# A change to a kernel

A Trainium2 kernel in raw Bass. Each change is traced through the code before it is run; then its result is given, and at the end why.

## The inputs

From the reference program:

~~~python
D_MODEL = 1024
BATCH = 1
SEQ = 256
DEPTH = 2
DEC_BATCH = 1
DEC_SEQ = 1024
PAST_LEN = 512
GRID_W = 64
HEAD_DIM = 64
NA_HEADS = 4
NA_KH = 8
NA_KW = 16
DIFF_HEADS = 4
DIFF_QK_DIM = 32
DIFF_V_DIM = 2 * DIFF_QK_DIM
FNET_GROUPS = 4
FNET_GROUP_DIM = 64
SWA_HEADS = 4
SWA_KV_HEADS = 2
SWA_WINDOW = 128
D_FF = 4 * D_MODEL
Q_BLOCK = 128
ROPE_BASE = 10000.0
NORM_EPS = 1e-6
NEG_INF = -1e30
NA_WIDTH = NA_HEADS * HEAD_DIM
DIFF_QK_WIDTH = DIFF_HEADS * 2 * DIFF_QK_DIM
DIFF_WIDTH = DIFF_HEADS * DIFF_V_DIM
FNET_WIDTH = FNET_GROUPS * FNET_GROUP_DIM
SWA_WIDTH = SWA_HEADS * HEAD_DIM
SWA_KV_WIDTH = SWA_KV_HEADS * HEAD_DIM
MIX_WIDTH = NA_WIDTH + DIFF_WIDTH + FNET_WIDTH + SWA_WIDTH
IN_WIDTH = 3 * NA_WIDTH + 2 * DIFF_QK_WIDTH + DIFF_WIDTH + FNET_WIDTH + SWA_WIDTH + 2 * SWA_KV_WIDTH
kernel_name = 'hybrid_diffusion_prefix_trunk_step'
~~~

The reference program's inputs, by name, type and shape:

~~~text
x_prompt: float32 [1, 256, 1024]
x_sample: float32 [1, 1024, 1024]
cache_na_k: float32 [1, 2, 512, 4, 64]
cache_na_v: float32 [1, 2, 512, 4, 64]
cache_diff_k: float32 [1, 2, 512, 4, 64]
cache_diff_v: float32 [1, 2, 512, 4, 64]
cache_swa_k: float32 [1, 2, 512, 2, 64]
cache_swa_v: float32 [1, 2, 512, 2, 64]
c: float32 [1, 1024]
c_ctx: float32 [1024]
w_ada: float32 [2, 1024, 6144]
b_ada: float32 [2, 6144]
norm1_g: float32 [2, 1024]
norm2_g: float32 [2, 1024]
w_in: float32 [2, 1024, 2304]
na_rpb: float32 [2, 4, 15, 31]
diff_lq1: float32 [2, 32]
diff_lk1: float32 [2, 32]
diff_lq2: float32 [2, 32]
diff_lk2: float32 [2, 32]
diff_subln_g: float32 [2, 64]
w_fourier: float32 [2, 256, 256]
swa_sink: float32 [2, 4]
w_out: float32 [2, 1024, 1024]
w_mlp1: float32 [2, 1024, 4096]
w_mlp2: float32 [2, 4096, 1024]
final_g: float32 [1024]
~~~

## The kernel

This version passes the check below. Parts that the changes do not touch are left out, as marked.

~~~python
import math
from collections import namedtuple
from contextlib import ExitStack
import numpy as np
import concourse.bass as bass
from concourse import mybir
F32 = mybir.dt.float32
F32R = mybir.dt.float32r
ALU = mybir.AluOpType
ACT = mybir.ActivationFunctionType
AX = mybir.AxisListType
P = 128
D = 1024
# ... lines 14 to 16 left out
TOK = LAT + SEQ
KEYS = LAT + PAST + SEQ
GRID_W, NA_KH, NA_KW = 64, 8, 16
# ... lines 20 to 26 left out
CHUNKS = [(0, 512), (512, 512), (1024, 256)]
NCH = len(CHUNKS)
# ... lines 29 to 35 left out
BR, BC = 2 * NA_KH - 1, 2 * NA_KW - 1
# ... lines 37 to 63 left out
    for kind, d in enumerate((32, HD)):
# ... lines 65 to 99 left out
    for v, (kind, h2, s) in enumerate((("B", 0, 0), ("B", 0, 1), ("B", 1, 0), ("B", 1, 1),
                                       ("A", 0, 0), ("D", 0, 0), ("A", 1, 0), ("D", 1, 0))):
# ... lines 102 to 150 left out
JOBS = attention_jobs()
NJ = len(JOBS)
# ... lines 153 to 155 left out
    return len(key_steps(JOBS[j][0], JOBS[j][3]))
PIECES = sum(n_pieces(j) for j in range(NJ))
STEPS = sum(n_steps(j) for j in range(NJ))
# ... lines 159 to 165 stand in the diff
    for j in range(NJ):
        n = n_steps(j)
        out += [(j, list(range(i, min(i + 2, n)))) for i in range(0, n, 2)]
    return out
SLOTS = slots()
NS = len(SLOTS)
FIRST_SLOT = [next(s for s in range(NS) if SLOTS[s][0] == j) for j in range(NJ)] + [NS]
SLOT_OF = {STEP0[j] + i: s for s, (j, steps) in enumerate(SLOTS) for i in steps}
def piece_slots():
    need = [0] * NS
    for j in range(NJ):
        for s in range(max(FIRST_SLOT[j] - PIECE_LEAD, 0), NS):
            need[s] = max(need[s], PIECE0[j + 1])
# ... lines 179 to 192 left out
ROW_AT = [max(FIRST_SLOT[j] - ROW_LEAD, -1) for j in range(NJ)]
assert all(MAXIMA_AT[j] < ROW_AT[j] or ROW_AT[j] < 0 for j in range(NJ)) and len(set(ROW_AT)) == NJ
TAKE_AT = [FIRST_SLOT[j + 1] + 1 for j in range(NJ)]
def third(s):
    return 2 * (s % 3)
# ... lines 198 to 200 left out
def piece_banks(g):
    s = next(s for s in range(NS) if g in SLOT_PIECES[s])
    first = (third(s + 1), 7)
    rest = (third(s - 1), third(s - 1) + 1)
    return first if g == SLOT_PIECES[s][0] else rest
def sum_groups():
    gs = []
    for j, (kind, _, _, c, _) in enumerate(JOBS):
        n = n_steps(j)
        g = 2 * SUM_SLOTS if kind == "B" and c < 2 else n
# ... lines 211 to 213 left out
NSUM = len(SUMS)
SUM_FIRST = {j: g for g, (j, i0, _) in enumerate(SUMS) if i0 == 0}
SUM_LAST = {j: g for g, (j, _, i1) in enumerate(SUMS) if i1 == n_steps(j)}
# ... lines 217 to 233 stand in the diff
    last, free = {}, {}
    for what, n, x, banks in order:
        free[what, n, x] = {last[b] for b in banks if b in last}
# ... lines 237 to 239 left out
def opens_sum(s):
    j, i0, _ = SUMS[SUM_OF[s]]
    return s == STEP0[j] + i0
# ... lines 243 to 245 left out
MORE = [g for g, (_, i0, _) in enumerate(SUMS) if i0]
# ... lines 247 to 253 left out
        form, kind, what = IN_UNITS[u]
        c0, n = CHUNKS[c]
# ... lines 256 to 271 left out
    for u, (form, kind, what) in enumerate(IN_UNITS):
# ... lines 273 to 364 left out
REST_DMAS = [{"B": 0, "A": 2, "D": 3}[JOBS[v * NCH][0]] + 3 * VALUES_FIRST[v] for v in range(NV)]
# ... lines 366 to 369 left out
PAIRS = [v for v in range(NV) if JOBS[v * NCH][0] != "B"]
NAO, NAO_RING = (len(PAIRS) + 2) * NCH - 3, 2
STORED_B = (len(PAIRS) - 1) * NCH
def ring_uses(l, idx):
    return (l * NAO + idx) // NAO_RING
def ring_slot(l, idx):
    return (l * NAO + idx) % NAO_RING
def ring_total(l, s, idx=NAO):
# ... lines 378 to 388 stand in the diff
B_STORED = [sum(1 for g in GROUPS if g.get("hi", -1) % 2 == b and 0 <= g.get("hi", -1) <=
                max(x["hi"] for x in GROUPS if "hi" in x and x["kind"] == "B")) for b in range(2)]
N_USES = [sum(1 for i in range(NN) if i % 2 == b) for b in range(2)]
# ... lines 392 to 394 left out
OUT_LAST = [2 * (NU_OUT * 2 + UNITS_AT[2].index(u) + 1) for u in range(NU_OUT)]
# ... lines 396 to 429 left out
def trunk(nc, I, O):
    ctx = ExitStack()
    ctx.enter_context(nc.allow_non_contiguous_dma(reason="small vectors are laid over the partitions"))
    def sem(name):
        return ctx.enter_context(nc.semaphore(name))
# ... lines 435 to 469 left out
    zero8 = put("zero8", [P, 8])
# ... lines 471 to 473 left out
    lam_s = put("lam_s", [P, 8])
    lam_i = put("lam_i", [P, 1])
    sub_g = put("sub_g", [P, 2])
    sink_c = put("sink_c", [P, 4])
# ... lines 478 to 511 left out
    mps, off = at("mps", [P, 2, 2, 4, 4], F32, MAX0)
# ... lines 513 to 585 left out
    o_b, off = at("o_b", [P, 2, TOK], F32, off)
    o_ad, off = at("o_ad", [P, TOK], F32, off)
# ... lines 588 to 604 left out
    rden = put("rden", [P, TOK])
    p_sink = put("p_sink", [P, 512])
    sn_t = [prob[x // 2][:, x % 2] for x in range(2 * NCH - 1)] + [p_sink]
    ao_hi = [put(f"ao_hi{i}", [P, 512], F32R) for i in range(NAO_RING)]
    ao_lo = [put(f"ao_lo{i}", [P, 512], F32R) for i in range(NAO_RING)]
# ... lines 610 to 652 left out
    a_init, a_tab, identr_rdy = sem("a_init"), sem("a_tab"), sem("identr_rdy")
# ... lines 654 to 659 left out
    s1_full, s1_max, m_col, m_rowp, m_rdy = sem("s1_full"), sem("s1_max"), sem("m_col"), sem("m_rowp"), [sem(f"m_rdy{i}") for i in range(3)]
    s2_full, s2_add, p_rdy, pv_done = sem("s2_full"), sem("s2_add"), sem("p_rdy"), sem("pv_done")
    sink_p, o_mul, o_free = sem("sink_p"), sem("o_mul"), sem("o_free")
    p_add, den_full, den_ev, den_more = sem("p_add"), sem("den_full"), sem("den_ev"), sem("den_more")
# ... lines 664 to 674 stand in the diff
                                                 sem("mlo_rdy"))
    y_full, y_ev, y_out = sem("y_full"), sem("y_ev"), sem("y_out")
    def pair_index(v, c):
        return PAIRS.index(v) * NCH + c if v < NV - 1 else NAO - NCH + c
    def settle(e):
        e.sem_inc(seen, 1)
    def barrier(e, k):
        settle(e)
        e.drain().then_inc(phase, 1)
        e.wait_ge(phase, 5 * k)
        settle(e)
# ... lines 686 to 689 left out
    def load_first(e, l, x):
        q, k = head_tiles(l, 0)[x]
        for row, pq, pk in ((0, 0, 0), (32, 1, 0), (64, 0, 1)):
            e.dma_start(q[row:row + 32].bitcast(F32), s_q["B"][pq, x * 64:x * 64 + 32]).then_inc(early_in[x], 16)
            e.dma_start(k[row:row + 32].bitcast(F32), s_k["B"][pk, x * 64:x * 64 + 32]).then_inc(early_in[x], 16)
        e.dma_start(k[96:97].bitcast(F32), ones_row(KEYS)).then_inc(early_in[x], 16)
    def load_head(e, l, v):
        kind, h2, half, _, _ = JOBS[v * NCH]
        b = v % 2
        if v >= 2:
            e.wait_ge(s2_full, l * STEPS + STEP0[(v - 1) * NCH])
        S, R = head_in[b], rest_in[b]
        if kind == "B":
            for x, (q, k) in enumerate(head_tiles(l, v)):
                r0 = (2 * h2 + x) * 64 + half * 32
                for row, pq, pk in ((32 * x, 0, 0), (32 - 32 * x, 1, 0), (64, 0, 1)):
                    e.dma_start(q[row:row + 32].bitcast(F32), s_q["B"][pq, r0:r0 + 32]).then_inc(S, 16)
                    e.dma_start(k[row:row + 32].bitcast(F32), s_k["B"][pk, r0:r0 + 32]).then_inc(S, 16)
# ... lines 708 to 710 left out
        for part, q, k, sm in ((0, q1[b], k1[b], S), (1, q2[b], k2[b], R)):
            e.dma_start(q.bitcast(F32), s_q[kind][part, h2 * P:(h2 + 1) * P]).then_inc(sm, 16)
            if kind == "A":
                e.dma_start(k.bitcast(F32), s_k["A"][part, h2 * P:(h2 + 1) * P]).then_inc(sm, 16)
            else:
                for x in range(2):
                    e.dma_start(k[x * 64:(x + 1) * 64].bitcast(F32), s_k["D"][part, h2 * 64:(h2 + 1) * 64]).then_inc(sm, 16)
    def load_bias(eng, l, h2, w):
        tab, sm = ((na_q, bq_in), (na_k, bk_in))[w]
        for x in range(2):
            for half, c0, r, n in BIAS_PARTS[w]:
                eng.dma_start(tab[half * 64:half * 64 + 64, x, c0:c0 + n * GRID_W],
                              s_toe[l, 2 * h2 + x, w, :, r * GRID_W:(r + n) * GRID_W]).then_inc(sm, 16)
    def load_values(e, l, v):
        kind, h2, _, _, _ = JOBS[v * NCH]
        S, w = rest_in[v % 2], VALUES_OF[v]
        if w >= 2:
            e.wait_ge(pv_done, l * STEPS + STEP0[(v - 1) * NCH])
        c0, n = {"A": (h2 * P, P), "B": (256 + h2 * P, P), "D": (896 + h2 * HD, HD)}[kind]
# ... lines 730 to 749 left out
    def hi_unit(pool, l, n, slot, prev):
# ... lines 751 to 754 left out
        pool.tensor_scalar(w_hi[slot], stage, 1.0, 0.0, ALU.mult, ALU.add).then_inc(whi_rdy, 1)
    def lo_unit(dve, l, n, slot):
        dve.wait_ge(whi_rdy, l * U_LAYER + n + 1)
        dve.tensor_tensor(w_lo[slot], stage, w_hi[slot].bitcast(F32), ALU.subtract).then_inc(wlo_rdy, 1)
# ... lines 759 to 780 left out
        c0, n = CHUNKS[c]
# ... lines 782 to 785 left out
        c0, n = CHUNKS[c]
# ... lines 787 to 792 left out
    def add_square(pool, nn, c, x):
# ... lines 794 to 799 left out
        pool.tensor_tensor(total, total, T.sq[x % 2][:, :n], ALU.add).then_inc(n_acc, 1)
# ... lines 801 to 813 left out
        c0, n = CHUNKS[c]
# ... lines 815 to 833 left out
        c0, n = CHUNKS[c]
# ... lines 835 to 845 left out
        c0, n = CHUNKS[c]
# ... lines 847 to 867 left out
    def _(sp):
# ... lines 869 to 894 left out
        for l in range(DEPTH):
# ... lines 896 to 915 left out
            def store(g):
# ... lines 917 to 935 left out
                if g["form"] != "n":
                    s = g["hi"] % 2
                    sp.wait_ge(zlo_rdy, l * NT + g["hi"] + 1)
                    what, kind, row = g["dst"]
# ... lines 940 to 952 left out
            for g in GROUPS:
                if g["i"] == U_GROUPS[1][5] or g["i"] - 2 in CACHE_AT[:-1]:
# ... lines 955 to 958 left out
                    sp.dma_start(cache_n, cache_src[b["kind"]][0, l].rearrange("(t p) h d -> p t (h d)", p=P)[
                        :, :, b["row"]:b["row"] + P]).then_inc(cache_in, 16)
# ... lines 961 to 1021 left out
            def denominators_out(j):
                c0, n = CHUNKS[JOBS[j][3]]
                v = JOBS[j][4]
                if SUM_LAST[j] in MORE:
                    sp.wait_ge(den_more, l * len(MORE) + MORE.index(SUM_LAST[j]) + 1)
# ... lines 1027 to 1036 left out
            def reciprocals(v):
# ... lines 1038 to 1040 left out
                if v:
                    sp.wait_ge(o_mul, l * NV + v)
# ... lines 1043 to 1045 left out
            def store_out(kind, h2, c):
# ... lines 1047 to 1049 left out
                r0 = {"A": 0, "B": 256, "D": 768}[kind] + h2 * P
                sp.wait_ge(ao_l, l * NAO + i + 1)
                for part, src in ((0, ao_hi[s]), (1, ao_lo[s])):
                    sp.dma_start(s_o[part, r0:r0 + P, c0:c0 + n], src[:, :n].bitcast(F32)).then_inc(ao_out[s], 16)
                stored[0] += 1
            sp.dma_start(swa_q, I["k_swa_mask_q"]).then_inc(a_tab, 16)
            sp.dma_start(swa_k, I["k_swa_mask_k"]).then_inc(a_tab, 16)
            sp.dma_start(sink_rows, I["k_sink_rows"].rearrange("s p n -> p s n")).then_inc(a_tab, 16)
            for x in range(2):
                sp.dma_start(sink_pair[64 * x:64 * x + 64], bass.AP(tensor=I["swa_sink"].tensor, offset=l * 4 + x,
                                                                    ap=[[0, 64], [2, 2]])).then_inc(a_tab, 16)
# ... lines 1061 to 1070 stand in the diff
                        load_values(sp, l, v + 1)
                if v == 1:
                    for tab in (na_q, na_k):
# ... lines 1074 to 1077 left out
                if kind == "D" and h2 == 0:
                    sp.wait_ge(s2_add, l * NADD + ADD0[v * NCH])
                    settle(sp)
                    load_bias(sp, l, 1, 1)
                if v == NV - 1:
                    sp.wait_ge(s1_max, l * 2 * PIECES + 2 * PIECE0[v * NCH])
                    settle(sp)
                    sp.wait_ge(s2_full, l * STEPS + STEP0[v * NCH])
                    settle(sp)
                    sp.wait_ge(s2_add, l * NADD + ADD0[v * NCH])
                    settle(sp)
                    sp.wait_ge(pv_done, l * STEPS + STEP0[v * NCH])
                    load_fourier()
                if v == 1:
                    sp.wait_ge(toe_in, (l + 1) * TOE_DMAS * 16)
                    settle(sp)
                    sp.wait_ge(b_init, (l + 1) * 8 * 16)
                    load_bias(sp, l, 0, 0)
                    load_bias(sp, l, 0, 1)
                if kind == "A" and h2 == 0:
                    load_fourier_early()
                denominators_out(v * NCH)
# ... lines 1100 to 1105 stand in the diff
            reciprocals(NV - 1)
            for s in range(NAO_RING):
                sp.wait_ge(ao_out[s], ring_total(l, s, STORED_B) * 32)
                settle(sp)
            sp.wait_ge(pv_done, (l + 1) * STEPS)
            settle(sp)
# ... lines 1112 to 1163 left out
    def _(pool):
        pool.sem_inc(mhi_rdy, CREDIT)
        pool.sem_inc(rp_2, CREDIT)
        for l in range(DEPTH):
# ... lines 1168 to 1171 left out
            def turned(g):
# ... lines 1173 to 1176 left out
                pool.tensor_tensor(rp2[r % 2], zf[r % 2], rope_t[r % 2][:, 0], ALU.mult).then_inc(rp_2, 1)
# ... lines 1178 to 1190 left out
                pool.wait_ge(a_init, l * 6 + 1 + x)
                pool.memset(sel_m[64 * x:64 * x + 1].bitcast(F32), 1.0).then_inc(a_init, 1)
            for i in range(3):
# ... lines 1194 to 1199 stand in the diff
                pool.wait_ge(rden_in, (l * NV + v + 1) * 32)
                if kind != "B":
                    done = sum(1 for p in PAIRS if p < v) * NCH
# ... lines 1203 to 1218 stand in the diff
                g = SUM_OF[s]
                total = acc[g % 2][:, :, q0:q0 + n]
                pool.wait_ge(p_rdy, l * STEPS + s + 1)
                if opens_sum(s - 1):
                    if g >= 2:
                        pool.wait_ge(den_full, l * NSUM + g - 1)
                    pool.tensor_tensor(total, prob[(s - 1) % NP_RING][:, :, :n], prob[s % NP_RING][:, :, :n], ALU.add
                                       ).then_inc(p_add, 1)
                else:
# ... lines 1228 to 1237 stand in the diff
            pool.wait_ge(o_dl, (l + 1) * 3)
            for u in range(NU_OUT):
                if u == 1:
                    for s in range(NAO_RING):
                        pool.wait_ge(ao_out[s], ring_total(l, s) * 32)
                        settle(pool)
# ... lines 1244 to 1298 left out
    def _(act):
# ... lines 1300 to 1304 left out
        def expand(l, h, r, strip):
            row = BR * GRID_W
# ... lines 1307 to 1330 left out
        for l in range(DEPTH):
# ... lines 1332 to 1396 left out
            act.wait_ge(lam_d, l * 5 + 2)
            act.activation(lam_s[:, 2:4], lam_s[:, 0:2], ACT.Exp).then_inc(lam_e, 1)
            def max_row(j):
                act.wait_ge(m_rowp, l * NJ + j + 1)
                if j > 3:
                    act.wait_ge(m_rdy[j % 3], l * LAYER_ROWS[j % 3] + M_ROWS[j - 3])
                act.activation(row_sb[j % 3], bank[0:8, ROW_BANK[j], 0:P], ACT.Copy, scale=-1.0).then_inc(row_ev, 1)
            def send_row(j):
                kind, _, _, c, v = JOBS[j]
                c0, n = CHUNKS[c]
                act.wait_ge(row_ev, l * (NJ - 1) + j)
                for x, (q, _) in enumerate(head_tiles(l, v)):
                    out = q[96:97, c0:c0 + n] if kind == "B" else m_neg[j % 3][64 * x:64 * x + 1, :n]
                    act.dma_start(out.bitcast(F32).rearrange("a (t p) -> a t p", p=P),
                                  row_sb[j % 3][4 * x:4 * x + n // P].bitcast(F32)).then_inc(m_rdy[j % 3], 16)
            def exponentials(j, i):
# ... lines 1413 to 1427 left out
                act.activation(out, src, ACT.Exp, scale=FS if kind == "B" else 1.0).then_inc(p_rdy, 1)
            def sink_row(j):
                _, h2, _, c, v = JOBS[j]
                n = CHUNKS[c][1]
                x = D_JOBS.index(j)
                if x:
                    act.wait_ge(den_full, l * NSUM + SUM_LAST[D_JOBS[x - 1]] + 1)
                else:
                    act.wait_ge(a_tab, (l + 1) * A_TAB)
# ... lines 1437 to 1439 left out
            def upper_out(idx, src, n):
                s = ring_slot(l, idx)
                if ring_uses(l, idx):
                    act.wait_ge(ao_out[s], ring_uses(l, idx) * 32)
                act.activation(ao_hi[s][:, :n], src, ACT.Copy).then_inc(ao_h, 1)
            def upper_pair(v, c):
                c0, n = CHUNKS[c]
                act.wait_ge(o_mul, l * NV + v + 1)
                if v == NV - 1 and c == 0:
                    act.activation(h_hi[:, KT - 1, c0:c0 + n], o_ad[:, c0:c0 + n], ACT.Copy).then_inc(o_dh, 1)
                    return
                upper_out(pair_index(v, c), o_ad[:, c0:c0 + n], n)
            def take(j):
                c0, n = CHUNKS[JOBS[j][3]]
                v = JOBS[j][4]
                act.wait_ge(pv_done, l * STEPS + STEP0[j + 1])
                if v >= 2:
                    act.wait_ge(o_mul, l * NV + v - 1)
# ... lines 1458 to 1487 left out
            def reciprocals_in(v):
                act.wait_ge(rden_out, l * NV * 16 + (v + 1) * 16)
                if v:
                    act.wait_ge(o_mul, l * NV + v)
                for x in range(2):
                    act.dma_start(rden[64 * x:64 * x + 64], bass.AP(tensor=s_rden.tensor, offset=(2 * v + x) * TOK,
                                                                    ap=[[0, 64], [1, TOK]])).then_inc(rden_in, 16)
            for s in range(NS + SUM_LAG + 1):
                if s in TAKE_AT:
                    take(TAKE_AT.index(s))
                if s in DEN_AT:
                    j = DEN_AT.index(s)
# ... lines 1500 to 1511 stand in the diff
                    denominators_in(DEN_IN_AT[s])
                if s in RDEN_OUT_AT:
                    reciprocals_out(RDEN_OUT_AT[s])
                if s in RDEN_IN_AT:
                    reciprocals_in(RDEN_IN_AT[s])
                if s in PAIR_AT:
                    upper_pair(*PAIR_AT[s])
            act.wait_ge(p_add, (l + 1) * NADDED)
            settle(act)
            for x in range(2 * NCH):
# ... lines 1522 to 1527 stand in the diff
                act.wait_ge(sn_full, l * 6 + x + 1)
                act.activation(sn_t[x][:, :n], bank[:, x % 2, :n], ACT.Sqrt, bias=eps_c, scale=1.0 / HD).then_inc(sn_std, 1)
# ... lines 1530 to 1590 left out
            def row(i):
# ... lines 1592 to 1619 left out
    def _(dve):
# ... lines 1621 to 1637 left out
        dve.tensor_scalar(cond_t[:, 1], cond_t[:, 0], 1.0, None, ALU.add).then_inc(cond_d, 1)
# ... lines 1639 to 1641 left out
        dve.tensor_tensor(cond, cond, cond_t[:, 2], ALU.mult).then_inc(cond_d, 1)
# ... lines 1643 to 1652 left out
        for l in range(DEPTH):
            def scales(l, w):
                for cd in range(2):
                    g0 = 8 * (3 * w + 1)
                    dve.scalar_tensor_tensor(out=mod_a[:, w, :, cd], in0=mods[l][:, g0:g0 + KT, cd], scalar=1.0,
                                             in1=gains[:, w], op0=ALU.add, op1=ALU.mult).then_inc(mod_rdy, 1)
            def next_modulation(j0, j1):
                for cd in range(2):
                    dve.tensor_tensor(mods[1][:, j0:j1, cd], bank[:, 7, 0:96].rearrange("p (j c) -> p j c", c=2)[:, j0:j1, cd],
                                      b_col[:, j0:j1], ALU.add).then_inc(nx_mods, 1)
            def next_mods(b, cd, k):
# ... lines 1664 to 1668 left out
                if k:
                    dve.wait_ge(nx_mac, x)
                    dve.scalar_tensor_tensor(out=nx_acc[:, cd], in0=nx_w[:, k], scalar=cond[:, k, cd:cd + 1],
                                             in1=nx_acc[:, cd], op0=ALU.mult, op1=ALU.add).then_inc(nx_mac, 1)
# ... lines 1673 to 1679 left out
            def lambdas():
                dve.tensor_tensor_reduce(rp1[:, 0:32], lam_v[:, 0], lam_v[:, 1], 1.0, 0.0, ALU.mult, ALU.add,
                                         lam_s[:, 0:1]).then_inc(lam_d, 1)
                dve.tensor_tensor_reduce(rp1[:, 32:64], lam_v[:, 2], lam_v[:, 3], 1.0, 0.0, ALU.mult, ALU.add,
                                         lam_s[:, 1:2]).then_inc(lam_d, 1)
            def lower(g, src, scale):
# ... lines 1686 to 1688 left out
                dve.scalar_tensor_tensor(out=z_lo[s][:, :n], in0=src[:, :n], scalar=scale, in1=z_hi[s][:, :n].bitcast(F32),
                                         op0=ALU.mult, op1=ALU.subtract).then_inc(zlo_rdy, 1)
            def evacuate(g):
                if g["form"] in ("t", "cache"):
                    lower(g, bank[:, g["i"] % 4], g.get("scale", 1.0))
                if g["i"] and GROUPS[g["i"] - 1]["form"] == "rope":
# ... lines 1695 to 1698 left out
                    dve.tensor_tensor(rp1, bank[:, 4 + r % 2], rope_t[r % 2][:, 1], ALU.mult).then_inc(rp_1, 1)
                    dve.wait_ge(rp_1, l * NR + r + 1 + CREDIT)
                    dve.wait_ge(rp_2, l * NR + r + 1 + CREDIT)
                    dve.tensor_tensor(zr[0], rp1, rp2[r % 2], ALU.add).then_inc(zr_rdy, 1)
# ... lines 1703 to 1711 left out
            def early_maxima(i, where):
                for j, p, x in EARLY_AT.get((i, where), ()):
                    n = EARLY.index((j, p, x))
                    t, y = row_pieces("B", JOBS[j][3])[p][:2]
                    dve.wait_ge(s1_full, l * 2 * PIECES + n + 1)
                    dve.tensor_reduce(mp[j % 2][:, x, t, y + 1:y + 2], bank[:, 6 + n % 2], AX.X, ALU.max).then_inc(s1_max, 1)
# ... lines 1718 to 1740 left out
            dve.wait_ge(s1_max, l * 2 * PIECES + len(EARLY))
            dve.tensor_reduce(mcol[0], mp[0][:, :, :, 1:4], AX.X, ALU.max).then_inc(m_col, 1)
            barrier(dve, l * PHASES + 1)
            def table_ready(sm, h2):
                dve.wait_ge(sm, (l * 2 + h2 + 1) * 2 * 16 * len(BIAS_PARTS[0]))
            def piece(j, p):
                kind, h2, _, c, v = JOBS[j]
                t, y, _, n, tab = row_pieces(kind, c)[p]
                g0 = PIECE0[j] + p
                if p == 0 and j >= 2:
                    dve.wait_ge(m_col, l * NJ + j - 1)
                if tab is not None and kind == "A":
                    table_ready(bq_in, h2)
                for x in range(2):
                    dve.wait_ge(s1_full, l * 2 * PIECES + 2 * g0 + x + 1)
                    src = bank[:, piece_banks(g0)[x], :n]
                    if tab is None:
                        dve.tensor_reduce(mp[j % 2][:, x, t, y + 1:y + 2], src, AX.X, ALU.max).then_inc(s1_max, 1)
                    else:
                        table = na_q[:, x, tab:tab + n] if kind == "A" else swa_q[:, tab:tab + n]
                        dve.tensor_tensor_reduce(src, src, table, 1.0, 3.0 * NEG, ALU.add, ALU.max,
                                                 mp[j % 2][:, x, t, y + 1:y + 2]).then_inc(s1_max, 1)
# ... lines 1763 to 1768 stand in the diff
                    most = dve.tensor_reduce(mcol[j % 2][:, :, t0:t1], mp[j % 2][:, :, t0:t1, (0 if kind == "D" else 1):np_ + 1], AX.X, ALU.max)
                most.then_inc(m_col, 1)
            def add_bias(j, i):
                kind, h2, _, c, _ = JOBS[j]
                _, q0, n, tab = key_steps(kind, c)[i]
                si = STEP0[j] + i
                b, out = step_bank(si), prob[si % NP_RING]
                if kind == "A":
                    table_ready(bk_in, h2)
                dve.wait_ge(pv_done, l * STEPS + si - NP_RING + 1)
                dve.wait_ge(p_add, l * NADDED + ADDED[si - NP_RING])
                settle(dve)
                dve.wait_ge(s2_full, l * STEPS + si + 1)
                if kind == "D":
                    for x in range(2):
                        add = dve.tensor_tensor(out[:, x, :n], bank[:, b + x, :n], swa_k[:, tab:tab + n], ALU.add)
                else:
                    for o, w, col in bias_segments(c, tab, q0, n):
                        add = dve.tensor_tensor(out[:, :, o:o + w], bank[:, b:b + 2, o:o + w], na_k[:, :, col:col + w], ALU.add)
                add.then_inc(s2_add, 1)
            def invert(v):
                dve.wait_ge(den_in, l * NV * 16 + (v + 1) * 16)
                if v:
                    dve.wait_ge(rden_out, l * NV * 16 + v * 16)
                if JOBS[v * NCH][2] == 0:
# ... lines 1794 to 1799 stand in the diff
                dve.wait_ge(ao_h, l * NAO + idx + 1)
                s = ring_slot(l, idx)
                dve.tensor_tensor(ao_lo[s][:, :n], src, ao_hi[s][:, :n].bitcast(F32), ALU.subtract).then_inc(ao_l, 1)
            def lower_direct(i, k, src, n):
                dve.wait_ge(o_dh, l * 3 + i + 1)
                dve.tensor_tensor(h_lo[:, k, 0:n], src, h_hi[:, k, 0:n].bitcast(F32), ALU.subtract).then_inc(o_dl, 1)
            def lower_pair(v, c):
                c0, n = CHUNKS[c]
                if v == NV - 1 and c == 0:
                    lower_direct(2, KT - 1, o_ad[:, c0:c0 + n], n)
                    return
                lower_out(pair_index(v, c), o_ad[:, c0:c0 + n], n)
            def more_sum(m):
                g = MORE[m]
                j = SUMS[g][0]
                n = CHUNKS[JOBS[j][3]][1]
                dve.wait_ge(den_full, l * NSUM + g + 1)
                dve.wait_ge(den_ev, l * NJ + j + 1)
# ... lines 1818 to 1846 stand in the diff
                    for i in steps:
                        if (j, i) in ADD_INDEX:
                            add_bias(j, i)
                    piece_at(s, 1)
# ... lines 1851 to 1863 stand in the diff
                dve.tensor_tensor(fc_e[:, t], fc_n[:, t], rev, ALU.add).then_inc(f_fold, 1)
                dve.tensor_tensor(fc_r[:, t], fc_n[:, t], rev, ALU.subtract).then_inc(f_fold, 1)
            for m in range(2):
# ... lines 1867 to 1872 stand in the diff
                dve.wait_ge(sn_std, l * 6 + x + 1)
                if x == 2:
                    invert(NV - 1)
                dve.reciprocal(prob[-1][:, x % 2, :n], sn_t[x][:, :n]).then_inc(sn_r, 1)
                dve.wait_ge(sn_r, l * 6 + x + 1)
                dve.scalar_tensor_tensor(out=sn_t[x][:, :n], in0=o_b[:, h2, c0:c0 + n], scalar=sub_g[:, 1:2],
                                         in1=prob[-1][:, x % 2, :n], op0=ALU.mult, op1=ALU.mult).then_inc(sn_o, 1)
# ... lines 1880 to 1885 left out
            def lower_fourier(c):
                c0, n = CHUNKS[c]
                for m in range(2):
                    dve.wait_ge(f_hi, (l * NCH + c) * 2 + m + 1)
                    dve.tensor_tensor(h_lo[:, 4 + m, c0:c0 + n], bank[:, (0 if c == 1 else 6) + m, :n],
                                      h_hi[:, 4 + m, c0:c0 + n].bitcast(F32), ALU.subtract).then_inc(f_lo, 1)
# ... lines 1892 to 1895 left out
            def residual(l, gate, q, bk, k, c):
# ... lines 1897 to 1900 left out
                dve.scalar_tensor_tensor(out=x, in0=bank[:, bk, :n], scalar=mods[l][:, gate + k, cd:cd + 1], in1=x,
                                         op0=ALU.mult, op1=ALU.add).then_inc(q_free, 1)
# ... lines 1903 to 1930 left out
            def hidden(b, bb, c):
                n = CHUNKS[c][1]
                buf = (bb * 3 + c) % 2
                for m in range(2):
# ... lines 1935 to 1938 left out
                    dve.tensor_tensor(m_f[m][:, :n], m_r[m][:, :n], m_r[m][:, :n], ALU.mult).then_inc(sqr_rdy, 1)
                for m in range(2):
                    x = b * 6 + (c * 2 + m)
                    dve.wait_ge(mhi_rdy, l * M_LAYER + x + 1 + CREDIT)
                    dve.tensor_tensor(m_lo[buf][:, m, :n], m_f[m][:, :n], m_hi[buf][:, m, :n].bitcast(F32),
                                      ALU.subtract).then_inc(mlo_rdy, 1)
# ... lines 1945 to 2011 left out
    def _(pe):
# ... lines 2013 to 2067 left out
        for l in range(DEPTH):
# ... lines 2069 to 2162 left out
            pe.wait_ge(m_col, l * NJ + 1)
# ... lines 2164 to 2186 left out
            def free(what, x=0):
                for form, n, y in sorted(FREE[what + (x,)]):
                    if form == "piece":
                        pe.wait_ge(s1_max, l * 2 * PIECES + 2 * n + y + 1)
                    elif form == "row":
                        pe.wait_ge(row_ev, l * (NJ - 1) + n)
                    elif form == "den":
                        if n in MORE:
                            pe.wait_ge(den_more, l * len(MORE) + MORE.index(n) + 1)
# ... lines 2196 to 2201 left out
            def max_row(j):
                pe.wait_ge(m_col, l * NJ + j + 1)
                free(("row", j))
                pe.matmul(bank[0:8, ROW_BANK[j], 0:P], mcol[j % 2].rearrange("p x t -> p (x t)"), ident_r, start=True, stop=True
                          ).then_inc(m_rowp, 1)
            def scores(j, i):
                kind, _, _, c, v = JOBS[j]
                key0, q0, n, _ = key_steps(kind, c)[i]
                si, b = STEP0[j] + i, v % 2
                if i == 0:
                    if j:
                        pe.wait_ge(m_rdy[j % 3], l * LAYER_ROWS[j % 3] + M_ROWS[j])
                    else:
                        pe.wait_ge(row0_rdy, (l + 1) * 2)
                    if kind != "B":
                        pe.wait_ge(rest_in[b], l * REST_ALL[b] + REST_IN[v])
                        pe.wait_ge(a_init, (l + 1) * 6)
                    settle(pe)
                qs = slice(CHUNKS[c][0] + q0, CHUNKS[c][0] + q0 + n)
                ks = slice(key0, key0 + P)
                s0 = step_bank(si)
                out = [bank[:, s0 + x, :n] for x in range(2)]
                free(("step", si))
                if kind == "B":
                    for x in range(2):
                        q, k = head_tiles(l, v)[x]
                        mm = pe.matmul(out[x], k[0:97, ks], q[0:97, qs], start=True, stop=True)
                    mm.then_inc(s2_full, 1)
                    return
                for y, (k, q) in enumerate(((k1[b], q1[b]), (k1[b], q2[b]), (k2[b], q1[b]))):
                    for x in range(2):
                        rows = slice(64 * x, 64 * x + 64)
                        pe.matmul(out[x], k[rows, ks], q[rows, qs], start=(y == 0), stop=False)
                for x in range(2):
                    rows = slice(64 * x, 64 * x + 64)
                    mm = pe.matmul(out[x], sel_m[rows], m_neg[j % 3][rows, q0:q0 + n], start=False, stop=True)
                mm.then_inc(s2_full, 1)
            def values(j, i):
                kind, _, _, c, v = JOBS[j]
                steps = key_steps(kind, c)
# ... lines 2242 to 2253 left out
            def sums(g):
# ... lines 2255 to 2257 left out
                pe.wait_ge(p_add, l * NADDED + ADDED[STEP0[j] + i1 - 1])
                free(("den", g))
                if sink:
                    pe.wait_ge(sink_p, l * len(D_JOBS) + D_JOBS.index(j) + 1)
# ... lines 2262 to 2267 left out
            def fold():
                pe.wait_ge(s1_max, (l + 1) * 2 * PIECES)
                settle(pe)
# ... lines 2271 to 2277 left out
                mm.then_inc(f_gp, 1)
            for s in range(NS + SUM_LAG):
                if s < NS:
# ... lines 2281 to 2290 stand in the diff
                if s == NS + SUM_LAG - 1:
                    fold()
                if s in SUM_AT:
                    sums(SUM_AT.index(s))
                if s < NS:
# ... lines 2296 to 2374 left out
            def row(i):
# ... lines 2376 to 2459 left out
~~~

## The check

Each version is built for the chip and then run in the instruction-level simulator with its race detector on. The run must end, and the outputs must be finite and agree with the reference within bounds. A version can fail by a data race, a semaphore race, a deadlock, NaN or inf, wrong values, a read of memory that it has not written, or a refusal by the build. The simulator fills memory that was never written with NaN and refuses most reads of bytes that still belong to an earlier tile.

## Change 1, to the kernel above

~~~diff
--- before.py
+++ after.py
@@ -159,7 +159,7 @@
 PIECE0 = [sum(n_pieces(i) for i in range(j)) for j in range(NJ + 1)]
 STEP0 = [sum(n_steps(i) for i in range(j)) for j in range(NJ + 1)]
 NV = NJ // NCH
-ROW_LEAD, PIECE_LEAD, HEAD_LEAD = 2, 4, 4
+ROW_LEAD, PIECE_LEAD, HEAD_LEAD = 2, 3, 4
 SUM_SLOTS, SUM_LAG = 3, 2
 def slots():
     out = []
@@ -217,17 +217,17 @@
 SUM_AT = [SLOT_OF[STEP0[j] + i1 - 1] + SUM_LAG for j, _, i1 in SUMS]
 SUM_OF = {STEP0[j] + i: g for g, (j, i0, i1) in enumerate(SUMS) for i in range(i0, i1)}
 assert len(set(SUM_AT)) == NSUM
-ROW_BANK = [third(s + 1) + 1 for s in ROW_AT]
+ROW_BANK = [7] * NJ
 DEN_BANK = [7 if g == NSUM - 1 else third(SUM_AT[g] + 2) + 1 for g in range(NSUM)]
 def bank_users():
     order = []
     for s in range(NS + SUM_LAG):
         if s < NS:
             order += [("piece", g, x, (piece_banks(g)[x],)) for g in SLOT_PIECES[s][:2] for x in range(2)]
-            order += [("row", j, 0, (ROW_BANK[j],)) for j in range(NJ) if ROW_AT[j] == s]
             for i in SLOTS[s][1]:
                 si = STEP0[SLOTS[s][0]] + i
                 order.append(("step", si, 0, (step_bank(si), step_bank(si) + 1)))
+            order += [("row", j, 0, (ROW_BANK[j],)) for j in range(NJ) if ROW_AT[j] == s]
         order += [("den", g, 0, (DEN_BANK[g],)) for g in range(NSUM) if SUM_AT[g] == s]
         if s < NS:
             order += [("piece", g, x, (piece_banks(g)[x],)) for g in SLOT_PIECES[s][2:] for x in range(2)]
@@ -378,11 +378,13 @@
     return sum(1 for g in range(l * NAO + idx) if g % NAO_RING == s)
 PAIR_OUT_AT = {FIRST_SLOT[(v + 1) * NCH] + 2: v for v in range(NV - 1)}
 DEN_IN_AT = {FIRST_SLOT[(v + 1) * NCH] + 3: v for v in range(NV - 1)}
-RECIP_AT = {FIRST_SLOT[(v + 1) * NCH] + 4: v for v in range(NV - 1)}
-RDEN_OUT_AT = {FIRST_SLOT[(v + 1) * NCH] + 5: v for v in range(NV - 1)}
-RDEN_IN_AT = {FIRST_SLOT[(v + 1) * NCH] + 6: v for v in range(NV - 1)}
-SCALE_AT = {FIRST_SLOT[(v + 1) * NCH] + 8: v for v in range(NV - 1)}
-PAIR_AT = {FIRST_SLOT[(v + 1) * NCH] + 9 + c: (v, c) for v in PAIRS if v < NV - 1 for c in range(NCH)}
+RECIP_AT = {FIRST_SLOT[(v + 1) * NCH] + 4 + (v < NV - 2): v for v in range(NV - 1)}
+RDEN_OUT_AT = {FIRST_SLOT[(v + 1) * NCH] + 5 + (v < NV - 2): v for v in range(NV - 1)}
+RDEN_IN_AT = {FIRST_SLOT[(v + 1) * NCH] + 6 + (v < NV - 2): v for v in range(NV - 1)}
+SCALE_AT = {FIRST_SLOT[(v + 1) * NCH] + 8 + (v < NV - 2): v for v in range(NV - 1)}
+PAIR_AT = {FIRST_SLOT[(v + 1) * NCH] + 9 + (v < NV - 2) + c: (v, c) for v in PAIRS if v < NV - 1 for c in range(NCH)}
+HALF_PAIRS = [v for v in range(NV) if JOBS[v * NCH][0] == "B" and JOBS[v * NCH][2]]
+HALVES_AT = {FIRST_SLOT[(4 + i) * NCH] + 2: v for i, v in enumerate(HALF_PAIRS)}
 A_TAB = 7 * 16
 D_JOBS = [j for j in range(NJ) if JOBS[j][0] == "D"]
 T_USES = [sum(1 for i in range(NT) if i % 2 == b) for b in range(2)]
@@ -664,11 +666,11 @@
     den_out = [sem(f"den_out{i}") for i in range(2)]
     den_in, den_rdy, rden_out, rden_in = sem("den_in"), sem("den_rdy"), sem("rden_out"), sem("rden_in")
     o_dh, o_dl = sem("o_dh"), sem("o_dl")
-    ao_h, ao_l, o_diff = sem("ao_h"), sem("ao_l"), sem("o_diff")
+    ao_h, ao_l, o_sum = sem("ao_h"), sem("ao_l"), sem("o_sum")
     ao_out = [sem(f"ao_out{i}") for i in range(NAO_RING)]
     den_inv = sem("den_inv")
     sn_sq, sn_full, sn_std, sn_r, sn_o = sem("sn_sq"), sem("sn_full"), sem("sn_std"), sem("sn_r"), sem("sn_o")
-    lam_d, lam_e = sem("lam_d"), sem("lam_e")
+    lam_d, lam_e, sink_cols = sem("lam_d"), sem("lam_e"), sem("sink_cols")
     o_in = [sem(f"o_in{i}") for i in range(NCH)]
     q_full, q_free = sem("q_full"), sem("q_free")
     p1_full, r_rdy, sqr_rdy, mhi_rdy, mlo_rdy = (sem("p1_full"), sem("r_rdy"), sem("sqr_rdy"), sem("mhi_rdy"),
@@ -1061,10 +1063,6 @@
             load_head(sp, l, 1)
             for v in range(NV):
                 kind, h2 = JOBS[v * NCH][:2]
-                if kind == "D" and h2 == 0:
-                    sp.wait_ge(s1_max, l * 2 * PIECES + 2 * PIECE0[v * NCH])
-                    settle(sp)
-                    load_bias(sp, l, 1, 0)
                 if v and v + 1 < NV:
                     load_head(sp, l, v + 1)
                     if VALUES_FIRST[v + 1]:
@@ -1100,6 +1098,10 @@
                 if v - 1 in PAIRS:
                     for cc in range(NCH):
                         store_out(JOBS[(v - 1) * NCH][0], JOBS[(v - 1) * NCH][1], cc)
+                if kind == "A" and h2 == 0:
+                    sp.wait_ge(s1_max, l * 2 * PIECES + 2 * PIECE0[(v + 1) * NCH])
+                    settle(sp)
+                    load_bias(sp, l, 1, 0)
                 denominators_out(v * NCH + 1)
             denominators_out(NJ - 1)
             denominators_in(NV - 1)
@@ -1194,6 +1196,24 @@
                 pool.wait_ge(a_init, l * 6 + 3 + i)
                 pool.memset(m_neg[i].bitcast(F32), -1.0e30).then_inc(a_init, 1)
             pool.wait_ge(a_init, l * 6 + 6)
+            def sinks(h2):
+                for x in range(2):
+                    put_in = pool.tensor_scalar(mps[:, :, x, :, 0], zero8.rearrange("p (i t) -> p i t", i=2),
+                                                sink_c[:, 2 * h2 + x:2 * h2 + x + 1], None, ALU.add)
+                put_in.then_inc(sink_cols, 1)
+            pool.wait_ge(lam_e, l + 1)
+            pool.tensor_tensor(lam_s[:, 4:5], lam_s[:, 3:4], lam_s[:, 2:3], ALU.subtract).then_inc(lam_d, 1)
+            pool.tensor_scalar(lam_s[:, 6:7], lam_i, -1.0, 1.0, ALU.mult, ALU.add).then_inc(lam_d, 1)
+            pool.wait_ge(lam_d, l * 5 + 4)
+            pool.tensor_tensor(lam_s[:, 5:6], lam_s[:, 4:5], lam_i, ALU.subtract)
+            pool.tensor_tensor(sub_g[:, 1:2], sub_g[:, 0:1], lam_s[:, 6:7], ALU.mult).then_inc(lam_d, 1)
+            sinks(0)
+            def lower_pair(v, c):
+                c0, n = CHUNKS[c]
+                idx = pair_index(v, c)
+                ring = idx % NAO_RING
+                pool.wait_ge(ao_h, l * NAO + idx + 1)
+                pool.tensor_tensor(ao_lo[ring][:, :n], o_ad[:, c0:c0 + n], ao_hi[ring][:, :n].bitcast(F32), ALU.subtract).then_inc(ao_l, 1)
             def scale(v):
                 kind, h2, half, _, _ = JOBS[v * NCH]
                 raw = o_raw[v % 2]
@@ -1203,16 +1223,21 @@
                     if done:
                         pool.wait_ge(ao_h, l * NAO + done)
                         pool.wait_ge(ao_l, l * NAO + done)
+                    pool.wait_ge(o_sum, (l + 1) * 2)
                     settle(pool)
                     pool.tensor_tensor(o_ad, raw, rden, ALU.mult).then_inc(o_mul, 1)
                 elif half == 0:
                     pool.tensor_tensor(o_b[:, h2], raw, rden, ALU.mult).then_inc(o_mul, 1)
                 else:
                     pool.wait_ge(o_mul, l * NV + v)
+                    if h2:
+                        pool.wait_ge(o_sum, l * 2 + h2)
                     settle(pool)
-                    pool.tensor_tensor(raw, raw, rden, ALU.mult).then_inc(o_diff, 1)
-                    pool.wait_ge(o_diff, l * 2 + h2 + 1)
-                    pool.tensor_tensor(o_b[:, h2], o_b[:, h2], raw, ALU.add).then_inc(o_mul, 1)
+                    pool.tensor_tensor(o_ad, raw, rden, ALU.mult).then_inc(o_mul, 1)
+            def halves(v):
+                h2 = JOBS[v * NCH][1]
+                pool.wait_ge(o_mul, l * NV + v + 1)
+                pool.tensor_tensor(o_b[:, h2], o_b[:, h2], o_ad, ALU.add).then_inc(o_sum, 1)
             def add_step(s):
                 j, i = STEP_JOB[s]
                 _, q0, n, _ = key_steps(JOBS[j][0], JOBS[j][3])[i]
@@ -1228,10 +1253,20 @@
                     pool.wait_ge(p_add, l * NADDED + ADDED[s] - 1)
                     pool.tensor_tensor(total, total, prob[s % NP_RING][:, :, :n], ALU.add).then_inc(p_add, 1)
             for s in range(STEPS):
+                if SLOT_OF[s] - 1 in PAIR_AT and s == STEP0[SLOTS[SLOT_OF[s]][0]] + SLOTS[SLOT_OF[s]][1][0]:
+                    lower_pair(*PAIR_AT[SLOT_OF[s] - 1])
+                if s == STEP0[D_JOBS[2] + 1]:
+                    pool.wait_ge(m_col, l * NJ + D_JOBS[2] + 1)
+                    sinks(1)
+                if SLOT_OF[s] in HALVES_AT and s == STEP0[SLOTS[SLOT_OF[s]][0]] + SLOTS[SLOT_OF[s]][1][0]:
+                    halves(HALVES_AT[SLOT_OF[s]])
                 if SLOT_OF[s] in SCALE_AT and s == STEP0[SLOTS[SLOT_OF[s]][0]] + SLOTS[SLOT_OF[s]][1][0]:
                     scale(SCALE_AT[SLOT_OF[s]])
                 if not opens_sum(s):
                     add_step(s)
+            for s in sorted(PAIR_AT):
+                if s >= NS - 1:
+                    lower_pair(*PAIR_AT[s])
             scale(NV - 1)
             pool.wait_ge(sn_o, l * 6 + 6)
             pool.wait_ge(ao_l, (l + 1) * NAO)
@@ -1500,12 +1535,13 @@
                     take_sum(j)
                     if j + 1 in D_JOBS:
                         sink_row(j + 1)
-                if s in ROW_AT:
-                    max_row(ROW_AT.index(s))
-                    send_row(ROW_AT.index(s))
                 if s < NS:
                     for i in SLOTS[s][1]:
                         exponentials(SLOTS[s][0], i)
+                        if s in ROW_AT and i == SLOTS[s][1][0]:
+                            max_row(ROW_AT.index(s))
+                if s in ROW_AT:
+                    send_row(ROW_AT.index(s))
                 if s in PAIR_OUT_AT:
                     pair_denominators_out(PAIR_OUT_AT[s])
                 if s in DEN_IN_AT:
@@ -1522,6 +1558,7 @@
                 c, h2 = divmod(x, 2)
                 c0, n = CHUNKS[c]
                 act.wait_ge(pv_done, (l + 1) * STEPS)
+                act.wait_ge(o_sum, (l + 1) * 2)
                 act.activation(sn_t[x][:, :n], o_b[:, h2, c0:c0 + n], ACT.Square).then_inc(sn_sq, 1)
             for x in range(2 * NCH):
                 n = CHUNKS[x // 2][1]
@@ -1763,6 +1800,8 @@
             def maxima(j):
                 kind, _, _, c, _ = JOBS[j]
                 dve.wait_ge(s1_max, l * 2 * PIECES + 2 * PIECE0[j + 1])
+                if kind == "D":
+                    dve.wait_ge(sink_cols, l * 2 + JOBS[j][1] + 1)
                 if j >= 2:
                     dve.wait_ge(m_rowp, l * NJ + j - 1)
                 for t0, t1, np_ in tile_runs(kind, c):
@@ -1794,6 +1833,7 @@
                     dve.reciprocal(den_r, den_c).then_inc(den_rdy, 1)
                 else:
                     dve.reciprocal(den_1, den_c).then_inc(den_inv, 1)
+                    dve.wait_ge(lam_d, l * 5 + 5)
                     dve.wait_ge(den_inv, l * 2 + JOBS[v * NCH][1] + 1)
                     dve.tensor_scalar(den_r, den_1, lam_s[:, 5:6], None, ALU.mult).then_inc(den_rdy, 1)
             def lower_out(idx, src, n):
@@ -1818,29 +1858,13 @@
                 if g - 1 in MORE:
                     dve.wait_ge(den_more, l * len(MORE) + m)
                 dve.tensor_tensor(den_sb[j % 2][:, :n], den_sb[j % 2][:, :n], bank[:, DEN_BANK[g], :n], ALU.add).then_inc(den_more, 1)
-            def sinks(h2):
-                for x in range(2):
-                    dve.tensor_scalar(mps[:, :, x, :, 0], zero8.rearrange("p (i t) -> p i t", i=2), sink_c[:, 2 * h2 + x:2 * h2 + x + 1],
-                                      None, ALU.add)
-            def lambda_now():
-                dve.wait_ge(lam_e, l + 1)
-                dve.wait_ge(a_tab, (l + 1) * A_TAB)
-                dve.tensor_tensor(lam_s[:, 4:5], lam_s[:, 3:4], lam_s[:, 2:3], ALU.subtract).then_inc(lam_d, 1)
-                dve.tensor_scalar(lam_s[:, 6:7], lam_i, -1.0, 1.0, ALU.mult, ALU.add).then_inc(lam_d, 1)
-                dve.wait_ge(lam_d, l * 5 + 4)
-                dve.tensor_tensor(lam_s[:, 5:6], lam_s[:, 4:5], lam_i, ALU.subtract)
-                dve.tensor_tensor(sub_g[:, 1:2], sub_g[:, 0:1], lam_s[:, 6:7], ALU.mult).then_inc(lam_d, 1)
-                dve.wait_ge(lam_d, l * 5 + 5)
             def piece_at(s, x):
                 if x < len(SLOT_PIECES[s]):
                     g = SLOT_PIECES[s][x]
                     piece(*PIECE_JOB[g])
                     if g + 1 in PIECE0:
                         maxima(PIECE_JOB[g][0])
-                    if g + 1 == PIECE0[D_JOBS[2] + 1]:
-                        dve.wait_ge(m_col, l * NJ + D_JOBS[2] + 1)
-                        sinks(1)
-            for s in range(NS + 1):
+            for s in range(NS):
                 if s < NS:
                     j, steps = SLOTS[s]
                     piece_at(s, 0)
@@ -1851,13 +1875,8 @@
                     if s in MORE_AT:
                         more_sum(MORE_AT.index(s))
                     piece_at(s, 2)
-                if s == 6:
-                    lambda_now()
-                    sinks(0)
                 if s in RECIP_AT:
                     invert(RECIP_AT[s])
-                if s in PAIR_AT:
-                    lower_pair(*PAIR_AT[s])
             for t in range(FKT):
                 rev = bank[:, 2 + t // 2, (1 - t % 2) * 256:(2 - t % 2) * 256]
                 dve.wait_ge(f_flip, l * 2 + 2)
@@ -1867,6 +1886,8 @@
                 dve.wait_ge(f_gp, l + 1)
                 dve.tensor_copy(g_cs[:, m], bank[:, m].rearrange("p (s n) -> p s n", s=2)).then_inc(f_g, 1)
                 dve.tensor_scalar(g_neg[:, m], bank[:, m, 256:512], -1.0, None, ALU.mult).then_inc(f_g, 1)
+            dve.wait_ge(ao_l, l * NAO + (len(PAIRS) - 1) * NCH)
+            dve.wait_ge(lam_d, l * 5 + 5)
             for x in range(2 * NCH):
                 c, h2 = divmod(x, 2)
                 c0, n = CHUNKS[c]
@@ -2281,10 +2302,10 @@
                     j, steps = SLOTS[s]
                     for g in SLOT_PIECES[s][:2]:
                         piece(*PIECE_JOB[g])
+                    for i in steps:
+                        scores(j, i)
                     if s in ROW_AT:
                         max_row(ROW_AT.index(s))
-                    for i in steps:
-                        scores(j, i)
                 if 1 <= s <= NS:
                     for i in SLOTS[s - 1][1]:
                         values(SLOTS[s - 1][0], i)
~~~

### Trace

1. The hunks, in order.
 - `PIECE_LEAD` goes from 4 to 3, which alters the slots of the score pieces.
 - `ROW_BANK` becomes PSUM bank 7 for all jobs, and the row user in `bank_users` moves behind the steps.
 - `RECIP_AT`, `RDEN_OUT_AT`, `RDEN_IN_AT`, `SCALE_AT` and `PAIR_AT` shift by one slot for `v < NV - 2`. `HALVES_AT` is new.
 - `o_diff` becomes `o_sum`, and `sink_cols` is new.
 - SP: `load_bias(sp, l, 1, 0)` moves into the first A iteration.
 - Pool gains `sinks`, the lambda arithmetic, `lower_pair` (`ao_hi`, `ao_lo`, `ao_h`, `ao_l`) and `halves` (`o_b`, `o_ad`, `o_sum`).
 - ACT: `max_row` follows the first exponential of the slot, `send_row` follows them all, and the squares wait on `o_sum`.
 - DVE: `maxima` waits on `sink_cols`, `invert` waits on `lam_d`, and `lambda_now`, `sinks` and the looped `lower_pair` go. Two waits stand before the last normalisation.
 - PE: `max_row` comes after the slot's scores.

2. Does `PIECE_LEAD = 3` break the row order? `piece_slots` requires all of job j's pieces by `FIRST_SLOT[j] - 3`, and the row is at `FIRST_SLOT[j] - 2`. The assertion `MAXIMA_AT[j] < ROW_AT[j]` can therefore still hold for unclamped slots. The computation between is left out, but the needed count forces this order.

3. Is bank 7 safe for rows? PE now issues two pieces, the scores, then the row, and `bank_users` lists them in that order. The row calls `free(("row", j))`. If the earlier user of bank 7 is a piece, it waits on `s1_max`. A later piece in bank 7 waits on `row_ev`. ACT reads the row after its first exponential, which needs `s2_full` from scores issued before the row. PE does not need that row to finish those scores, so no cycle appears here.

4. `halves` and `o_ad`. The jobs run as v = 0..3 of kind B, then A, D, A, D. `HALF_PAIRS` is [1, 3]. `scale(1)` writes `o_ad`. `halves(1)` comes at `FIRST_SLOT[12] + 2`, and `scale(3)` at `FIRST_SLOT[12] + 9`, waiting on `o_sum >= l*2 + 1`. `halves(3)` comes at `FIRST_SLOT[15] + 2`, and `scale(4)` at `FIRST_SLOT[15] + 9`, waiting on `(l + 1) * 2`. `halves` itself waits on `o_mul >= l*NV + v + 1`, which covers both inputs. Every `scale` still gives one `o_mul`, so NV = 8 per layer stands. ACT's squares wait on `o_sum`. This part holds.

5. `lam_d`. DVE gives 2 in `lambdas`. Pool gives 2, waits for `l*5 + 4`, and gives the fifth. The count per layer remains 5. `invert` waits on `l*5 + 5` before it reads `lam_s[:, 5:6]`. In `sinks` only the second of two Pool instructions increments. The Trainium skill says each Q7 core takes instructions in order and completion requires all eight cores, so completion of the second covers the first. The count closes.

6. The removed DVE block also held `dve.wait_ge(a_tab, (l + 1) * A_TAB)`. Who now orders `swa_q` and `swa_k`? SP loads them with `.then_inc(a_tab, 16)`. DVE's `piece` reads `swa_q` for kind D and `add_bias` reads `swa_k`, and neither has an `a_tab` wait. `table_ready` is called for kind A only. `sink_cols` comes from Pool, whose added lines wait on `lam_e` and not on `a_tab`. ACT's `sink_row` waits on it, but for the first D job it runs after the preceding job's sums, while D pieces are read three slots ahead of the job. No printed `a_tab` wait orders the load with the first D piece. DVE lines 1718 to 1740 and Pool lines 1178 to 1190 are left out and could hold such a wait, so this remains a strong suspicion.

7. Pool's `lower_pair` uses `ring = idx % NAO_RING`. Does that agree with `ring_slot(l, idx) = (l * NAO + idx) % NAO_RING`? `PAIRS` is [4, 5, 6, 7], NCH = 3, so `NAO = (4 + 2) * 3 - 3 = 15`, and `NAO_RING = 2`. Layer 0: idx 0 gives 0 in both, idx 1 gives 1, idx 8 gives 0. They agree.

8. Layer 1 (`DEPTH = 2`): `ring_slot(1, 0) = 15 % 2 = 1`, while Pool takes 0. For idx 1 ACT takes slot 16 % 2 = 0 and Pool takes 1. For idx 8 ACT takes slot 1 and Pool takes 0. The two disagree on all nine calls from `PAIR_AT`, since v = 4, 5, 6 give idx 0 to 8.

9. What orders these accesses in layer 1? ACT's `upper_out` for idx 0 writes `ao_hi[1]` and raises `ao_h` to 16. Pool waits `ao_h >= 16`, reads `ao_hi[0]` and writes `ao_lo[0]`. ACT's idx 1 writes `ao_hi[0]` after only `o_mul` and `ao_out[0] >= ring_uses(1, 1) * 32 = 8 * 32`. Those 8 uses of slot 0 are layer 0's idx 0, 2, ..., 14, so the wait does not cover Pool's read for idx 0. ACT's write of `ao_hi[0]` and Pool's read of it have nothing between them.

10. Is SP affected too? `store_out` waits `ao_l >= l*NAO + i + 1` and stores `ao_hi[s]` and `ao_lo[s]`. The line that sets s is left out. Since it increments `ao_out[s]` and ACT waits on it by `ring_slot`, s has to follow `ring_slot` for those counts to work. The store of idx 0 then reads `ao_lo[1]`, while Pool's idx 1 writes `ao_lo[1]` after waiting only on `ao_h >= 17`. ACT reached 17 by `ao_out[0]`, not `ao_out[1]`, so that DMA read is unordered with the write as well. The stored low half would be layer 0's.

11. Would correct indexing hide it? With the matching slot, ACT's reuse wait on `ao_out[s]` implies the store, which implies Pool's subtraction. That chain is what the wrong parity cuts. The values are also wrong: Pool forms `o_ad` minus another chunk's upper half.

12. Remaining places. The SP bias load now waits on `s1_max` at `PIECE0[(v + 1) * NCH]`, with v = 4, so all pieces of the first A pair have read `na_q`. It precedes the second A pair. The final DVE wait `ao_l >= l*NAO + 9` covers Pool's nine calls before DVE makes the later ones. The trailing Pool loop issues any pair at slot NS - 1 or beyond. These hold.

13. Weighing. The certain fault is the ring parity in layer 1. It gives unordered accesses on `ao_hi[0]` and `ao_lo[1]` before the outputs are compared. The lost `a_tab` wait, if nothing else orders the load, would be met sooner, in layer 0, and is also a data race. Wrong values would come only after either. The forecast is a data race.

Verdict before the run: it fails with a data race (chance of passing: 3 in 100).

### Result

The version read memory that it had not written, or went out of bounds.

~~~text
RuntimeError: Attempt to read data for sbuf tensor ao_hi0_208 (id: 165) accessed memory that's potentially conflicting with
  - cache_n_104 (line 447, 
~~~

## Trying a fix

Step 8 finds the fault: in layer 1 Pool's first `lower_pair` reads `ao_hi[0]`, the message's `ao_hi0_208`, while ACT filled `ao_hi[1]`; `cache_n_104` likely shares those bytes. The message is cut at line 447. Step 6's lost `a_tab` wait is restored too.

~~~diff
--- before.py
+++ after.py
@@ -1203,4 +1203,6 @@
                 put_in.then_inc(sink_cols, 1)
             pool.wait_ge(lam_e, l + 1)
+            pool.wait_ge(a_tab, (l + 1) * A_TAB)
+            settle(pool)
             pool.tensor_tensor(lam_s[:, 4:5], lam_s[:, 3:4], lam_s[:, 2:3], ALU.subtract).then_inc(lam_d, 1)
             pool.tensor_scalar(lam_s[:, 6:7], lam_i, -1.0, 1.0, ALU.mult, ALU.add).then_inc(lam_d, 1)
@@ -1212,5 +1214,5 @@
                 c0, n = CHUNKS[c]
                 idx = pair_index(v, c)
-                ring = idx % NAO_RING
+                ring = ring_slot(l, idx)
                 pool.wait_ge(ao_h, l * NAO + idx + 1)
                 pool.tensor_tensor(ao_lo[ring][:, :n], o_ad[:, c0:c0 + n], ao_hi[ring][:, :n].bitcast(F32), ALU.subtract).then_inc(ao_l, 1)
@@ -1876,4 +1878,7 @@
                         more_sum(MORE_AT.index(s))
                     piece_at(s, 2)
+                if s == 6:
+                    dve.wait_ge(a_tab, (l + 1) * A_TAB)
+                    settle(dve)
                 if s in RECIP_AT:
                     invert(RECIP_AT[s])
~~~

With `ring_slot(l, idx)` Pool uses the slot that ACT filled and SP stores, in both layers, so ACT's wait on `ao_out` covers the reuse. DVE again waits for `a_tab` at slot 6, and Pool does so before its lambda arithmetic. No increment changes. The Pool wait could deadlock only if a load counted by `a_tab` depended on Pool's later work, which is unlikely. A second fault in layer 1 remains the main risk. Chance of passing: 80 in 100.

The patched version passed the check.

The run confirms the patch as a whole; it was not run on a chip. `ring_slot(l, idx)` cures the fault and gives up nothing. The two `a_tab` waits were not tested alone and rest on left-out lines. Pool's adds order: its lambda work and later adds start behind those loads. "No increment changes" is false: each `settle` adds one to `seen`; the data semaphores keep their counts.

## Why change 1 failed

The deciding rule comes from the code and the message: a reader must use the slot that its writer filled, and the simulator refuses most reads of bytes that now belong to another tensor. Before the change DVE lowered these chunks through `lower_out`, which takes its slot from `ring_slot(l, idx)`, as ACT's `upper_out` does. By the code a chip would be harmed too: in layer 1 Pool would subtract a wrong upper half and put the result in the wrong `ao_lo` (not run).

The trace in hindsight. Steps 7 to 10 reached the cause, but step 13 forecast the wrong failure: "The forecast is a data race." Step 9 looked only forward, to ACT's next write. It never asked who wrote those bytes last before Pool's first read in layer 1. `upper_pair` fills slot 1 first and slot 0 one slot of the schedule later, and `sp.dma_start(cache_n, ...)` runs in each layer before attention. Together with tensors placed by explicit offsets through `at`, that made a stale or foreign read worth ranking first, although the overlap itself is not printed.

Step 10's "The stored low half would be layer 0's" assumed in the same way that nothing had reused the bytes since.

Step 6 called the lost `a_tab` wait "a strong suspicion", and step 13 counted it as a race met sooner. The message reported no such race. The patched version adds the wait together with the index, so its pass does not tell whether the wait was needed. Another line may order the load.

To carry over. When a ring buffer's consumer moves to another engine, compare its slot formula with the producer's in every layer. A count per layer that is not a multiple of the ring's size shifts the slots; here the odd count 15 flips the parity in the second layer. Then ask who last wrote the wrongly chosen slot before asking who writes it next.
